# A change to a kernel

A Trainium2 kernel in Tile. Each change is traced through the code before it is run; then its result is given, and at the end why.

## The inputs

From the reference program:

~~~python
D_MODEL = 2048
BATCH = 1
SEQ = 256
DEPTH = 1
HEAD_DIM = D_MODEL // 16
FOX_HEADS = 6
SWA_HEADS = 6
SWA_KV_HEADS = 2
MEM_HEADS = 4
MEM_LEN = 256
WINDOW = 128
Q_BLOCK = 128
D_FF = 5632
EPS = 1e-6
NEG_INF = -1e30
FOX_W = FOX_HEADS * HEAD_DIM
SWA_Q_W = SWA_HEADS * HEAD_DIM
SWA_KV_W = SWA_KV_HEADS * HEAD_DIM
MEM_W = MEM_HEADS * HEAD_DIM
MIX_WIDTH = FOX_W + SWA_Q_W + MEM_W
IN_SPLITS = [FOX_W, FOX_W, FOX_W, FOX_HEADS, SWA_Q_W, SWA_KV_W, SWA_KV_W, MEM_W]
IN_WIDTH = int(sum(IN_SPLITS))
IN_CUTS = [int(c) for c in np.cumsum(IN_SPLITS)[:-1]]
kernel_name = "hybrid_fox_swa_memory_macaron"
_drawn_inputs = setup_inputs
def setup_inputs(seed: int = 0) -> dict:
    key = jax.random.key(seed)
    ks = jax.random.split(key, 32)
    f32 = jnp.float32
    def w(k, shape, fan_in):
        return jax.random.normal(k, shape, f32) * (fan_in ** -0.5)
    def gain(k, shape):
        return 1.0 + 0.02 * jax.random.normal(k, shape, f32)
    L = DEPTH
    return {
        "x": jax.random.normal(ks[0], (BATCH, SEQ, D_MODEL), f32),
        "mem": jax.random.normal(ks[1], (BATCH, MEM_LEN, D_MODEL), f32),
        "ffn1_norm": gain(ks[2], (L, D_MODEL)),
        "ffn1_gate": w(ks[3], (L, D_MODEL, D_FF), D_MODEL),
        "ffn1_up": w(ks[4], (L, D_MODEL, D_FF), D_MODEL),
        "ffn1_down": w(ks[5], (L, D_FF, D_MODEL), D_FF),
        "mix_norm": gain(ks[6], (L, D_MODEL)),
        "mem_norm": gain(ks[7], (L, D_MODEL)),
        "w_in": w(ks[8], (L, D_MODEL, IN_WIDTH), D_MODEL),
        "forget_bias": jax.random.uniform(ks[9], (L, FOX_HEADS), f32, 1.0, 4.0),
        "w_mem_k": w(ks[10], (L, D_MODEL, MEM_W), D_MODEL),
        "w_mem_v": w(ks[11], (L, D_MODEL, MEM_W), D_MODEL),
        "fox_q_gain": gain(ks[12], (L, HEAD_DIM)),
        "fox_k_gain": gain(ks[13], (L, HEAD_DIM)),
        "swa_q_gain": gain(ks[14], (L, HEAD_DIM)),
        "swa_k_gain": gain(ks[15], (L, HEAD_DIM)),
        "swa_sinks": jax.random.normal(ks[16], (L, SWA_HEADS), f32),
        "mem_q_gain": gain(ks[17], (L, HEAD_DIM)),
        "mem_k_gain": gain(ks[18], (L, HEAD_DIM)),
        "w_out": w(ks[19], (L, MIX_WIDTH, D_MODEL), MIX_WIDTH),
        "ffn2_norm": gain(ks[20], (L, D_MODEL)),
        "ffn2_gate": w(ks[21], (L, D_MODEL, D_FF), D_MODEL),
        "ffn2_up": w(ks[22], (L, D_MODEL, D_FF), D_MODEL),
        "ffn2_down": w(ks[23], (L, D_FF, D_MODEL), D_FF),
    }
def setup_inputs(seed=0):
    import zlib
    import numpy as np
    out = dict(_drawn_inputs(seed))
    spreads = {}
    factors = {'ffn1_norm': 6.214,
     'mix_norm': 6.513,
     'mem_norm': 8.0,
     'fox_q_gain': 8.0,
     'fox_k_gain': 8.0,
     'swa_q_gain': 8.0,
     'swa_k_gain': 8.0,
     'swa_sinks': 103.597,
     'mem_q_gain': 8.0,
     'mem_k_gain': 8.0,
     'ffn2_norm': 7.552}
    for name, (base, spread) in spreads.items():
        noise = np.random.default_rng([zlib.crc32(name.encode()), seed]).standard_normal(out[name].shape)
        drawn = base * np.exp(spread * noise) if base else spread * noise
        out[name] = __import__('jax').numpy.asarray(drawn.astype(out[name].dtype))
    for name, factor in factors.items():
        out[name] = (out[name] * factor).astype(out[name].dtype)
    return out
~~~

## The kernel

This version passes the check below. Parts that the changes do not touch are left out, as marked.

~~~python
# ... lines 1 to 4 stand in the diff
from concourse.masks import make_identity
from concourse._compat import with_exitstack
F32 = mybir.dt.float32
F32R = mybir.dt.float32r
I32 = mybir.dt.int32
AF = mybir.ActivationFunctionType
ALU = mybir.AluOpType
AX = mybir.AxisListType
PSUM = bass.MemoryType.PSUM
P = 128
D = 2048
NK = D // P
SEQ = 256
NT = SEQ // P
DFF = 5632
NF = DFF // P
# ... lines 21 to 23 left out
KB = 2
RSQRT_SEED = float(0x5F3759DF)
FOX_Q, FOX_K, FOX_V, FOX_F = 0, 768, 1536, 2304
SWA_Q, SWA_K, SWA_V, MEM_Q = 2310, 3078, 3334, 3590
# ... lines 28 to 48 stand in the diff
            if self.lane[n] is None and not started:
# ... lines 50 to 63 stand in the diff
    def take(self):
        i, self.asked = self.asked, self.asked + 1
        while self.taken < i or i >= self.n and i - self.n not in self.back:
            yield 1
        self.taken += 1
        return i
    def give(self, i):
        self.back.add(i)
@with_exitstack
def hybrid_layer(ctx, tc, x, mem, ffn1_norm, ffn1_gate, ffn1_up, ffn1_down, mix_norm, mem_norm,
# ... lines 74 to 78 left out
    gate1, up1, down1 = ffn1_gate[0], ffn1_up[0], ffn1_down[0]
    gate2, up2, down2 = ffn2_gate[0], ffn2_up[0], ffn2_down[0]
    w_in, w_mem_k, w_mem_v, w_out = w_in[0], w_mem_k[0], w_mem_v[0], w_out[0]
    cpool = ctx.enter_context(tc.tile_pool(name="const", bufs=1))
    r1 = ctx.enter_context(tc.tile_pool(name="r1", bufs=1))
    wpool = ctx.enter_context(tc.tile_pool(name="w", bufs=2))
    small = ctx.enter_context(tc.tile_pool(name="small", bufs=3))
    shift = ctx.enter_context(tc.tile_pool(name="shift", bufs=1))
    shift.tile([P, 8], F32, name="shift")
    ps = ctx.enter_context(tc.tile_pool(name="ps", bufs=1, space=PSUM))
    dpool = ctx.enter_context(tc.tile_pool(name="scratch", bufs=1, space=bass.MemoryType.DRAM))
    def psum(tag, name):
# ... lines 91 to 98 stand in the diff
    graw1 = junk1[0:NK, 0:P]
    def load_x(queue, k0, nk):
        cols = slice(k0 * P, (k0 + nk) * P)
        queue.dma_start(x_sb[:, :, cols], xv[:, :, cols])
    load_x(nc.sync, 0, 2)
    nc.scalar.dma_start(graw1, ffn1_norm[0].rearrange("(k p) -> k p", p=P))
    load_x(nc.scalar, 2, 2)
    first_w = [wpool.tile([P, KB, 512], F32, tag="raw", bufs=4, name=f"first_w{i}") for i in range(2)]
    for k in range(2 * KB):
        nc.sync.dma_start(first_w[k // KB][:, k % KB, :], gate1[k * P:(k + 1) * P, 0:512])
# ... lines 109 to 116 left out
    for _ in range(10):
# ... lines 118 to 125 left out
    sink6 = cpool.tile([P, 6], F32, name="sink6")
    nsink6 = cpool.tile([P, 6], F32, name="nsink6")
# ... lines 128 to 131 left out
    def constants(tag):
# ... lines 133 to 152 left out
        for i, (base, mult, step) in enumerate(((0, 1, -1), (-1, -1, 1), (0, 1, -1))):
            nc.gpsimd.affine_select(out=dist[:, i * P:(i + 1) * P], in_=dist[:, i * P:(i + 1) * P],
                                    compare_op=ALU.is_ge, fill=1e33, base=base, pattern=[[step, P]],
                                    channel_multiplier=mult)
# ... lines 157 to 159 left out
        yield 1
        nc.vector.tensor_copy(gT[:, NK:NK + NG], gp[:, 0, 0:NG])
# ... lines 162 to 169 stand in the diff
        y = small.tile([P, 16], I32, tag="rs_y", name=f"y_{name}")[:, :n]
        nc.vector.tensor_scalar(out=v, in0=ss, scalar1=inv, scalar2=EPS, op0=ALU.mult, op1=ALU.add)
        nc.vector.tensor_scalar(out=t, in0=v.bitcast(I32), scalar1=1, scalar2=None,
                                op0=ALU.logical_shift_right)
        nc.vector.tensor_scalar(out=y, in0=t, scalar1=-1.0, scalar2=RSQRT_SEED, op0=ALU.mult, op1=ALU.add)
        nc.vector.tensor_scalar(out=v, in0=v, scalar1=-0.5, scalar2=None, op0=ALU.mult)
        yf, tf = y.bitcast(F32), t.bitcast(F32)
        for _ in range(3):
            nc.vector.tensor_tensor(out=tf, in0=yf, in1=yf, op=ALU.mult)
# ... lines 179 to 194 stand in the diff
    def transpose_chunk(xT, src, k0, nk, g0, name, pause=1, hi_dve=False, tag2=None):
        def stages(tag):
            sv, dst = src(), xT()
            tp = psum(tag, f"tp_{name}").rearrange("p a b -> p (a b)").rearrange("p (k s) -> p k s", k=4)
            tv = [tp[:, k, :] for k in range(4)]
            if tag2 and nk > 1:
# ... lines 201 to 208 left out
            for k in range(nk):
                g = gT[:, g0 + k0 + k:g0 + k0 + k + 1]
                if hi_dve:
                    nc.vector.tensor_scalar(out=dst[:, k0 + k, 0, :], in0=tv[k], scalar1=g, scalar2=None,
                                            op0=ALU.mult)
                else:
                    nc.scalar.activation(dst[:, k0 + k, 0, :], tv[k], AF.Copy, scale=g)
                nc.vector.scalar_tensor_tensor(out=dst[:, k0 + k, 1, :], in0=tv[k], scalar=g,
                                               in1=dst[:, k0 + k, 0, :].bitcast(F32), op0=ALU.mult,
# ... lines 218 to 266 stand in the diff
        return rsqrt(tot, NT, 1.0 / D, name)
    def mm_rows(acc, aT, kt, wh, wl, first, last):
        w = wh.shape[-1]
        for t in range(NT):
            hi, lo = aT[:, kt, 0, t * P:(t + 1) * P], aT[:, kt, 1, t * P:(t + 1) * P]
            nc.tensor.matmul(acc[:, t, :w], hi, wh, start=first, stop=False)
            nc.tensor.matmul(acc[:, t, :w], hi, wl, start=False, stop=False)
            nc.tensor.matmul(acc[:, t, :w], lo, wh, start=False, stop=last)
    def project(acc, aT, w, c0, width, kts, nk_all, done, name, before=None):
# ... lines 276 to 295 stand in the diff
                hi, lo = (aT[:, k0 + j, i, t * P:(t + 1) * P] for i in range(2))
                nc.tensor.matmul(acc[:, t, :], hi, wh, start=False, stop=False)
                nc.tensor.matmul(acc[:, t, :], hi, wl, start=False, stop=False)
                nc.tensor.matmul(acc[:, t, :], lo, wh, start=False, stop=j == n - 1)
# ... lines 300 to 316 stand in the diff
        for a, v in ((0, wh), (1, wh), (0, wl)):
            for t in range(NT):
                nc.tensor.matmul(acc[:, t, :], aT[:, 0, a, t * P:(t + 1) * P], v, start=a == 0 and v is wh,
                                 stop=False)
        one = split_one(1)
        x_tiles(2)
        mm_rows(acc, aT, 1, *one, False, False)
# ... lines 324 to 337 stand in the diff
            lanes.tick()
    def ffn(xT, before, first, stats, wg, wu, wd, after, beside, last, name):
        with tc.tile_pool(name=f"h_{name}", bufs=1, reuse_waits="tile") as hpool, \
                tc.tile_pool(name=f"ht_{name}", bufs=2, reuse_waits="tile") as htmp:
            hT = hpool.tile([P, NF, 2, SEQ], F32R, name=f"hT_{name}")
# ... lines 343 to 357 stand in the diff
                if j == 0 and first:
                    project_first(acc, xT, wg, *first, f"{name}g{j}")
                else:
                    project(acc, xT, wg, j * 512, 512, [(0, NK)], NK, 0, f"{name}g{j}",
# ... lines 362 to 364 left out
                g = htmp.tile([P, NT, 512], F32, tag="g", bufs=2, name=f"gs{name}{j}")
# ... lines 366 to 379 left out
            for c in range(4):
# ... lines 381 to 387 left out
                project(acc, hT, wd, c * 512, 512, [(0, NF - ending)], NF, 0, f"{name}d{c}",
                        None if c else before_d)
                if ending:
                    project_end(acc, hT, wd, c * 512, NF - ending, ending, f"{name}d{c}", landed)
                else:
                    for t in range(NT):
                        landed(t, 0, 512)
            if beside:
# ... lines 396 to 407 stand in the diff
            k0, nk = XTRANS[k]
            cut = x_sb[:, :, k0 * P:(k0 + nk) * P]
            tags = ("l1", "l0") if k0 == 1 else ("l0", "l1")
            for _ in transpose_chunk(lambda: x0T, lambda: cut, k0, nk, G_FFN1, f"x0_{k0}", 0, k0 == 0,
# ... lines 412 to 418 stand in the diff
    for c in range(4):
        lanes.run(f"ss0_{c}", sum_stages(ss0, xchunk, c, 4 + c))
    lanes.run("x0T", after_x0T())
    lanes.put("consts", constants, ("x0T",))
    memv = mem.rearrange("(t p) d -> p t d", p=P)
    memTs = []
    def turns_a(htmp, turn_tile):
        yield 10
        lanes.finish("consts")
        memTs.append(r1.tile([P, NK, 2, SEQ], F32R, tag="r1", name="memT"))
        for c in range(4):
            raw = htmp.tile([P, NT, 512], F32, tag="g", bufs=2, name=f"mraw{c}")
# ... lines 431 to 441 stand in the diff
    def after1(c, t, c0, width):
        if t == NT - 1:
            x1_there.add(c)
            square_sums(ss1, xchunk(c), c)
# ... lines 446 to 452 stand in the diff
        rm = row_rstd(ssm, "mem")
        slots = {"q": Slots(1), "s": Slots(2), "turn": Slots(2)}
# ... lines 455 to 465 stand in the diff
            s = small.tile([P, NT, 4], F32, tag="hs", name=f"hs_{name}")
            cols = lambda h: slice(off + h * HD, off + (h + 1) * HD)
# ... lines 468 to 512 stand in the diff
        def turns_x1():
# ... lines 514 to 529 stand in the diff
            slots["turn"].give(i3)
        lanes.run("x1T", turns_x1())
        r1s = row_rstd(ss1, "x1")
        acc = psum("acc", "mk")
        project(acc, memT, w_mem_k, 0, 512, [(0, NK)], NK, 0, "mk")
        lanes.run("mk", heads_T(acc, 4, rm, 5, mkT, "mk"))
        acc = psum("acc", "mv")
        project(acc, memT, w_mem_v, 0, 512, [(0, NK)], NK, 0, "mv")
        lanes.finish("mk", "x1T")
        qkv = r1.tile([P, 32 * SEQ], F32, tag="r1", name="qkv")
        heads = qkv.rearrange("p (n s) -> p n s", s=SEQ)
        mqT, fqT, fkT = heads[:, 0:4, :], heads[:, 4:10, :], heads[:, 10:16, :]
        sqT, skT = heads[:, 16:22, :], heads[:, 22:24, :]
        fv = heads[:, 24:30, :].rearrange("p n s -> p (n s)").rearrange("p (t w) -> p t w", t=NT)
        sv = heads[:, 30:32, :]
        mixT = mx.tile([P, 16, 2, SEQ], F32R, name="mixT")
# ... lines 546 to 549 left out
        nck = nck_all[0:6, 0, :]
        nck_dram = dpool.tile([6, 3 * P], F32, name="nck_dram")
# ... lines 552 to 559 stand in the diff
            return acc
        def put_heads(h0, po):
            split(mixT[:, h0:h0 + 2, 0, :], mixT[:, h0:h0 + 2, 1, :], po[:, :, 0:SEQ])
        def normalise(part, sm, name):
            ri = small.tile([P, NT, 2], F32, tag="ri", name=f"ri_{name}")
            nc.vector.reciprocal(out=ri, in_=sm)
            for i in range(2):
                for t in range(NT):
                    p = part(i, t)
                    nc.vector.tensor_scalar(out=p, in0=p, scalar1=ri[:, t, i:i + 1], scalar2=None, op0=ALU.mult)
# ... lines 570 to 583 stand in the diff
            nc.tensor.matmul(cp[:, 0, 8:14], tri, lf[:, 1, :], start=False, stop=True)
            nc.tensor.matmul(cp[0:6, 1, 0:3 * P], lf[:, 0, :], tri3, start=True, stop=False)
# ... lines 586 to 589 left out
            nc.vector.tensor_scalar(out=nck, in0=cp[0:6, 1, 0:3 * P], scalar1=-1.0, scalar2=None,
                                    op0=ALU.mult)
# ... lines 592 to 594 left out
            lanes.run("mask", add_mask())
        SEG = (slice(0, P), slice(P, 3 * P))
        pTs, held = {}, {}
# ... lines 598 to 606 stand in the diff
            for i in range(2):
                q, k = qT(h0 + i), kT(h0 + i)
                for t, keys in enumerate((k[:, 0:P], k)):
                    nc.tensor.matmul(sp[:, i, SEG[t]], q[:, t * P:(t + 1) * P], keys, start=True, stop=True)
            if fox:
                s = mx.tile([P, 2, 3 * P], F32, name=f"ss_{name}")
            else:
                held[name], s = yield from take("s", f"ss_{name}")
# ... lines 615 to 621 stand in the diff
                        nc.vector.scalar_tensor_tensor(
                            out=s[:, i, SEG[t]], in0=sp[:, i, SEG[t]], scalar=cq[:, t, h0 + i:h0 + i + 1],
                            in1=nck_all[:, h0 + i, SEG[t]], op0=ALU.add, op1=ALU.add)
                else:
                    slope = 2.0 ** (-8.0 * (h0 + i + 1) / 6)
                    nc.vector.scalar_tensor_tensor(out=s[:, i, :], in0=dist, scalar=-slope,
                                                   in1=sp[:, i, 0:3 * P], op0=ALU.mult, op1=ALU.add)
# ... lines 629 to 631 left out
            if not fox:
                nc.vector.tensor_tensor(out=nm, in0=nm,
                                        in1=nsink6[:, None, h0:h0 + 2].to_broadcast([P, NT, 2]),
# ... lines 635 to 641 stand in the diff
                                            in1=sink6[:, None, h0:h0 + 2].to_broadcast([P, NT, 2]),
                                            op=ALU.add)
                    nc.scalar.activation(es, es, AF.Exp)
                for i in range(2):
# ... lines 646 to 652 stand in the diff
                yield 1
            if not by_pe:
                def rest():
                    yield from probabilities()
                    yield from turn_p(s, f"p_{name}")
                lanes.run(f"p_{name}", rest())
                return
            yield from probabilities()
            pp = psum(tag, f"pt_{name}")
# ... lines 662 to 668 stand in the diff
        def values(tag, h0, v, mix0, name):
            po = psum(tag, f"o_{name}")
            pT = pTs[name]
            for i in range(2):
# ... lines 673 to 679 stand in the diff
        def fox_logits(h0):
            return lambda tag: logits(tag, h0, lambda h: fqT[:, h, :], lambda h: fkT[:, h, :], True,
                                      f"f{h0}", h0 > 0)
        def fox_values(h0):
            return lambda tag: values(tag, h0, lambda h: (fv[:, 0, h * HD:(h + 1) * HD],
                                                          fv[:, 1, h * HD:(h + 1) * HD]), 0, f"f{h0}")
        def swa_logits(h0):
            return lambda tag: logits(tag, h0, lambda h: sqT[:, h, :], lambda h: skT[:, h // 3, :], False,
# ... lines 688 to 695 left out
        def mem_stages(tag, h0):
            name = f"m{h0}"
            sp = psum(tag, f"s_{name}")
            for i in range(2):
                for t in range(NT):
                    nc.tensor.matmul(sp[:, i, t * SEQ:(t + 1) * SEQ], mqT[:, h0 + i, t * P:(t + 1) * P],
                                     mkT[:, h0 + i, :], start=True, stop=True)
            nm = small.tile([P, 2, NT], F32, tag="nmm", name=f"nm_{name}")
# ... lines 704 to 722 stand in the diff
            def stages(tag):
# ... lines 724 to 726 left out
                for i in range(2):
# ... lines 728 to 734 stand in the diff
        lanes.run("mv", rows(acc, rm, mv))
        acc = chunk(MEM_Q, 512, "mq")
        lanes.run("mq", heads_T(acc, 4, r1s, 4, mqT, "mq"))
        for h in (0, 2):
            lanes.put(f"ml{h}", mem_logits(h), ("mk", "mq"))
            lanes.put(f"m{h}", mem_values(h), (f"p_m{h}", "mv"))
        acc = chunk(FOX_F, 390, "sqa")
        for t in range(NT):
            nc.vector.scalar_tensor_tensor(out=z[:, t, :], in0=acc[:, t, 0:6], scalar=r1s[:, t:t + 1],
                                           in1=bias6, op0=ALU.mult, op1=ALU.add)
        lanes.run("sqa", heads_T(acc, 3, r1s, 2, sqT[:, 0:3, :], "sqa", 6))
        lanes.put("forget", forget)
        acc = chunk(SWA_K, 512, "skv")
        lanes.run("sv", rows(acc, r1s, sv, 256))
        lanes.run("sk", heads_T(acc, 2, r1s, 3, skT, "sk"))
        lanes.put("wl0", swa_logits(0), ("sqa", "sk"))
        acc = chunk(SWA_Q + 384, 384, "sqb")
        lanes.run("sqb", heads_T(acc, 3, r1s, 2, sqT[:, 3:6, :], "sqb"))
        for h in (2, 4):
            lanes.put(f"wl{h}", swa_logits(h), ("sqa", "sqb", "sk"))
        for h in (0, 2, 4):
            lanes.put(f"w{h}", swa_values(h), (f"p_w{h}", "sv"))
        for half, (a, b) in (("a", (0, 3)), ("b", (3, 6))):
            for g, (c0, dst) in enumerate(((FOX_Q, fqT), (FOX_K, fkT))):
                name = f"f{'qk'[g]}{half}"
                acc = chunk(c0 + a * HD, 384, name)
                lanes.run(name, heads_T(acc, 3, r1s, g, dst[:, a:b, :], name, by_pe=name == "fkb"))
            if half == "a":
                lanes.put("f0", fox_logits(0), ("mask", "fqa", "fka"))
            else:
                for h in (2, 4):
                    lanes.put(f"f{h}", fox_logits(h), ("mask", "fqa", "fka", "fqb", "fkb"))
        for half, a in (("a", 0), ("b", 384)):
            acc = chunk(FOX_V + a, 384, f"fv{half}")
            lanes.run(f"fv{half}", rows(acc, r1s, fv[:, :, a:a + 384]))
            if half == "a":
                lanes.put("v0", fox_values(0), ("p_f0", "fva"))
            else:
                for h in (2, 4):
                    lanes.put(f"v{h}", fox_values(h), (f"p_f{h}", "fva", "fvb"))
        lanes.finish("w0", "w2", "w4", "m0", "m2")
        early, late = [(6, 10)], [(0, 6)]
# ... lines 777 to 789 stand in the diff
            xc = xchunk(c)
            nc.vector.tensor_tensor(out=xc, in0=acc, in1=xc, op=ALU.add)
            if c < 3:
                lanes.run(f"bT{c}", turn(xchunk(c), f"x2{c}", lambda tmp, c=c: scaled(x2T, tmp, 4 * c, G_FFN2)))
            else:
                lanes.put(f"bT{c}", transpose_chunk(lambda: x2T, lambda: xchunk(3), 12, 4, G_FFN2, "x2_3"))
            lanes.run(f"ss2_{c}", sum_stages(ss2, xchunk, c, 3))
        lanes.finish("bT0", "bT1", "bT2")
# ... lines 798 to 809 left out
_OUTS = [((1, 256, 2048), "float32")]
def kernel(**inputs):
# ... lines 812 to 818 left out
    for name in _INS:
        a = _np.ascontiguousarray(inputs[name])
        arrays[f"in_{name}_dram"] = a
        args.append(nc.dram_tensor(f"in_{name}_dram", a.shape, _mybir.dt.from_np(a.dtype), kind="ExternalInput").ap())
    for i, (shape, dtype) in enumerate(_OUTS):
        dt = _mybir.dt.from_np(_np.dtype(dtype))
        args.append(nc.dram_tensor(f"out_{i}_dram", shape, dt, kind="ExternalOutput").ap())
# ... lines 826 to 828 left out
    got = tuple(r.results[0][f"out_{i}_dram"] for i in range(len(_OUTS)))
    return got[0]
~~~

## The check

Each version is built for the chip and then run in the instruction-level simulator with its race detector on. The run must end, and the outputs must be finite and agree with the reference within bounds. A version can fail by a data race, a semaphore race, a deadlock, NaN or inf, wrong values, a read of memory that it has not written, or a refusal by the build. The simulator fills memory that was never written with NaN and refuses most reads of bytes that still belong to an earlier tile. Tile gives a tile its slot at its first write; tiles of one tag take their slots in the order in which the code first writes them, while other ready work may be reordered; a deadlock over slots is found when the kernel is built. The race detector takes semaphore waits and drains, with what follows from them, as order. Queue order serves between TensorE's matmuls and transposes, except in the row-tile case below; on another engine it does not order a compute instruction's write after an earlier compute instruction's read, whatever the distance. It also counts as data races, when nothing orders them, two engines on one PSUM bank and 32-partition quadrant, reads included; two matmuls from different row tiles of one tiling mode into one bank and quadrant; and two Pool instructions in which different Q7 cores both read or both write the same 16 partitions, the cores being counted from each operand's start partition. A wait on an engine's compute instruction covers its earlier compute instructions. Most reads of SBUF or PSUM bytes last written under another tensor's name are refused, padding included.

## Change 1, to the kernel above

~~~diff
--- before.py
+++ after.py
@@ -1,4 +1,3 @@
-from contextlib import ExitStack
 import concourse.bass as bass
 import concourse.tile as tile
 from concourse import mybir
@@ -28,21 +27,25 @@
 class Lanes:
     def __init__(self):
         self.queue, self.free, self.lane, self.done = [], [], [None, None], set()
+        self.room = [0.0, 0.0]
     def put(self, name, make, needs=()):
         self.queue.append((name, make, needs))
     def run(self, name, gen):
-        self.free.append([name, gen, 0])
+        self.free.append([name, gen, 0, (0.0, 0.0)])
     def _step(self, item):
         item[2] -= 1
-        if item[2] > 0:
+        if item[2] > 0 or any(cost and room <= 0 for cost, room in zip(item[3], self.room)):
             return True
+        self.room = [room - cost for cost, room in zip(item[3], self.room)]
         try:
-            item[2] = next(item[1])
+            r = next(item[1])
+            item[2], item[3] = (r, (0.0, 0.0)) if isinstance(r, int) else (r[0], r[1:])
             return True
         except StopIteration:
             self.done.add(item[0])
             return False
-    def tick(self):
+    def tick(self, room=(0.0, 0.0)):
+        self.room = [min(a + b, b) for a, b in zip(self.room, room)]
         self.free = [i for i in self.free if self._step(i)]
         started = False
         for n in range(2):
@@ -50,14 +53,14 @@
                 for q in self.queue:
                     if all(d in self.done for d in q[2]):
                         self.queue.remove(q)
-                        self.lane[n] = [q[0], q[1](f"l{n}"), 0]
+                        self.lane[n] = [q[0], q[1](f"l{n}"), 0, (0.0, 0.0)]
                         started = True
                         break
             if self.lane[n] is not None and not self._step(self.lane[n]):
                 self.lane[n] = None
     def finish(self, *names):
         while not all(n in self.done for n in names):
-            self.tick()
+            self.tick((1.2, 1.2))
 class Slots:
     def __init__(self, n):
         self.n, self.asked, self.taken, self.back = n, 0, 0, set()
@@ -91,8 +94,7 @@
         return ps.tile([P, 2, 512], F32, tag=tag, bufs=2 if tag == "acc" else 1, name=name)
     lanes = Lanes()
     XLOAD = {}
-    opening = ExitStack()
-    opening.enter_context(tc.manual_schedule())
+    ctx.enter_context(tc.manual_schedule())
     x_sb = cpool.tile([P, NT, D], F32, name="x_sb")
     xv = x.rearrange("(t p) d -> p t d", p=P)
     junk1 = small.tile([P, 512], F32, tag="junk", bufs=1, name="graw1")
@@ -162,8 +164,7 @@
         for i in (0, 2, 4):
             nc.vector.tensor_scalar(out=gT[:, 64 + i:65 + i], in0=gT[:, 64 + i:65 + i],
                                     scalar1=float(HD) ** -0.5, scalar2=None, op0=ALU.mult)
-        tc.keep_in_program_order(
-            nc.vector.tensor_scalar(out=nsink6, in0=sink6, scalar1=-1.0, scalar2=None, op0=ALU.mult))
+        nc.vector.tensor_scalar(out=nsink6, in0=sink6, scalar1=-1.0, scalar2=None, op0=ALU.mult)
     def rsqrt(ss, n, inv, name):
         v = small.tile([P, 16], F32, tag="rs_v", name=f"v_{name}")[:, :n]
         t = small.tile([P, 16], I32, tag="rs_t", name=f"t_{name}")[:, :n]
@@ -179,16 +180,30 @@
             nc.vector.tensor_tensor(out=tf, in0=tf, in1=v, op=ALU.mult)
             nc.vector.scalar_tensor_tensor(out=yf, in0=tf, scalar=1.5, in1=yf, op0=ALU.add, op1=ALU.mult)
         return yf
-    def load_w(w, k0, nk, c0, width, name):
-        raw = wpool.tile([P, KB, 512], F32, tag="raw", bufs=4, name=f"raw_{name}")
-        hi = wpool.tile([P, KB, 512], F32R, tag="hi", bufs=3, name=f"hi_{name}")
-        lo = wpool.tile([P, KB, 512], F32R, tag="lo", bufs=3, name=f"lo_{name}")
-        r, h, l = (t[:, :nk, :width] for t in (raw, hi, lo))
-        nc.sync.dma_start(
-            r, w[k0 * P:(k0 + nk) * P, c0:c0 + width].rearrange("(k p) c -> p k c", p=P))
-        nc.scalar.copy(h, r)
-        nc.vector.tensor_tensor(out=l, in0=r, in1=h.bitcast(F32), op=ALU.subtract)
+    AHEAD = [1]
+    plan, traced = [], []
+    def plan_w(w, c0, width, k0, n, name):
+        for k in range(k0, k0 + n, KB):
+            plan.append((w, k, c0, width, name))
+    def load_w(w, k0, c0, width, name):
+        raw = wpool.tile([P, KB, 512], F32, tag="raw", bufs=4, name=f"raw_{name}_{k0}")
+        hi = wpool.tile([P, KB, 512], F32R, tag="hi", bufs=3, name=f"hi_{name}_{k0}")
+        lo = wpool.tile([P, KB, 512], F32R, tag="lo", bufs=3, name=f"lo_{name}_{k0}")
+        r, h, l = (t[:, :, :width] for t in (raw, hi, lo))
+        if name in XLOAD and k0 in XLOAD[name]:
+            load_x(nc.sync, *XLOAD[name][k0])
+        nc.sync.dma_start(r, w[k0 * P:(k0 + KB) * P, c0:c0 + width].rearrange("(k p) c -> p k c", p=P))
+        split(h, l, r)
         return h, l
+    def weights(name, k):
+        while plan and len(traced) < 1 + AHEAD[0]:
+            traced.append((plan[0][4], plan[0][1], load_w(*plan.pop(0))))
+        got = traced.pop(0)
+        assert got[:2] == (name, k), (got[:2], name, k)
+        return got[2]
+    def room(width):
+        t = 0.93 * KB * 6 * (width + 32) / 2400
+        return t - 0.17 - 1.03e-3 * KB * width, t - 0.22 - 0.81e-3 * KB * width
     def split(dst_hi, dst_lo, src):
         nc.scalar.copy(dst_hi, src)
         nc.vector.tensor_tensor(out=dst_lo, in0=src, in1=dst_hi.bitcast(F32), op=ALU.subtract)
@@ -218,49 +233,45 @@
                                                op1=ALU.subtract)
             yield 1
         return stages
-    def turn_out(tmp, src, name, wait=2):
+    def turn_out(tmp, src, name):
         nt, nk = src.shape[1], src.shape[2] // P
         n = nk * 32
         tmp = tmp[:, 0:nt * 4 * n]
         for t in range(nt):
-            tc.keep_in_program_order(
-                nc.vector.transpose(
-                    out=tmp.rearrange("p (t b k s) -> p t k b s", b=4, t=nt, s=32)[:, t],
-                    in_=src[:, t, :].rearrange("p (k b f) -> p k b f", b=4, f=32)))
-        yield wait
+            nc.vector.transpose(out=tmp.rearrange("p (t b k s) -> p t k b s", b=4, t=nt, s=32)[:, t],
+                                in_=src[:, t, :].rearrange("p (k b f) -> p k b f", b=4, f=32))
         far = dpool.tile([nt, 4, 32, 4, n], F32, name=f"far_{name}")
         for a in range(4):
-            nc.sync.dma_start(far[:, :, :, a, :].rearrange("t b f n -> f (t b) n"),
-                              tmp[32 * a:32 * a + 32, :].rearrange("f (c n) -> f c n", n=n))
-        yield 2
+            nc.gpsimd.dma_start(far[:, :, :, a, :].rearrange("t b f n -> f (t b) n"),
+                                tmp[32 * a:32 * a + 32, :].rearrange("f (c n) -> f c n", n=n))
         return far
     def turn_in(dst, far):
         nt, n = far.shape[0], far.shape[4]
-        return (dst[:, 0:nt * 4 * n].rearrange("p (t n) -> p t n", t=nt),
-                far.rearrange("t b f a n -> (b f) t (a n)"))
+        nc.gpsimd.dma_start(dst[:, 0:nt * 4 * n].rearrange("p (t n) -> p t n", t=nt),
+                            far.rearrange("t b f a n -> (b f) t (a n)"))
     def turned(dst, nt=NT, nk=4):
         return dst[:, 0:nt * 4 * nk * 32].rearrange("p (c k s) -> p k c s", c=4 * nt, s=32)
     def scaled(xT, raw, k0, g0):
         rv = turned(raw)
         for k in range(4):
+            if k % 2 == 0:
+                yield k // 2, 1.0, 1.0
             g = gT[:, g0 + k0 + k:g0 + k0 + k + 1]
             hi, lo = (xT[:, k0 + k, i, :].rearrange("p (c s) -> p c s", s=32) for i in range(2))
             nc.scalar.activation(hi, rv[:, k], AF.Copy, scale=g)
             nc.vector.scalar_tensor_tensor(out=lo, in0=rv[:, k], scalar=g, in1=hi.bitcast(F32), op0=ALU.mult,
                                            op1=ALU.subtract)
-            if k % 2:
-                yield 1
     def turn_chunk(xT, src, tile, k0, g0, name):
-        far = yield from turn_out(tile(f"out_{name}"), src, name)
+        yield 0, 1.4, 0.0
+        far = turn_out(tile(f"out_{name}"), src, name)
         raw = tile(f"in_{name}")
-        nc.sync.dma_start(*turn_in(raw, far))
-        yield 3
+        turn_in(raw, far)
+        yield 5
         yield from scaled(xT, raw, k0, g0)
     def square_sums(ss, src, c):
         for t in range(NT):
             junk = small.tile([P, 512], F32, tag="junk", bufs=1, name="junk")
-            tc.keep_in_program_order(
-                nc.scalar.activation(junk, src[:, t, :], AF.Square, accum_out=ss[:, t, c:c + 1]))
+            nc.scalar.activation(junk, src[:, t, :], AF.Square, accum_out=ss[:, t, c:c + 1])
     def row_rstd(ss, name):
         tot = small.tile([P, NT], F32, tag="rowtot", name=f"tot_{name}")
         nc.vector.tensor_reduce(out=tot, in_=ss, axis=AX.X, op=ALU.add)
@@ -276,20 +287,19 @@
         for k0, n in kts:
             k = k0
             while k < k0 + n:
-                b = min(KB, k0 + n - k)
                 if before:
                     before(k)
-                wh, wl = load_w(w, k, b, c0, width, f"{name}_{k}")
-                for j in range(b):
+                wh, wl = weights(name, k)
+                for j in range(KB):
                     mm_rows(acc, aT, k + j, wh[:, j, :], wl[:, j, :], done == 0, done == nk_all - 1)
                     done += 1
-                k += b
-                lanes.tick()
+                k += KB
+                lanes.tick(room(width))
         return done
     def project_end(acc, aT, w, c0, k0, n, name, landed):
         tiles = []
         for k in range(k0, k0 + n, KB):
-            wh, wl = load_w(w, k, KB, c0, 512, f"{name}_{k}")
+            wh, wl = weights(name, k)
             tiles += [(wh[:, j, :], wl[:, j, :]) for j in range(KB)]
         for t in range(NT):
             for j, (wh, wl) in enumerate(tiles):
@@ -300,17 +310,13 @@
             for c, width in ((0, 256), (256, 256)) if t else ((0, 512),):
                 landed(t, c, width)
         lanes.tick()
-    def project_first(acc, aT, w, x_tiles, ordered, name):
+    def project_first(acc, aT, w, x_tiles, name):
         pairs = [[wpool.tile([P, KB, 512], F32R, tag=tag, bufs=3, name=f"{tag}_{name}_{2 * i}")
                   for tag in ("hi", "lo")] for i in range(2)]
         def split_one(k):
             h, l = (t[:, k % KB, :] for t in pairs[k // KB])
             split(h, l, first_w[k // KB][:, k % KB, :])
             return h, l
-        def batch(k):
-            if k in XLOAD:
-                load_x(nc.sync, *XLOAD[k])
-            return load_w(w, k, KB, 0, 512, f"{name}_{k}")
         x_tiles(0)
         wh, wl = split_one(0)
         x_tiles(1)
@@ -324,14 +330,14 @@
         lanes.tick()
         two, three = split_one(2), split_one(3)
         mm_rows(acc, aT, 2, *two, False, False)
-        nxt = batch(4)
+        traced.append((name, 4, load_w(*plan.pop(0))))
         x_tiles(4)
         mm_rows(acc, aT, 3, *three, False, False)
         lanes.tick()
         for k in range(4, NK, KB):
-            (wh, wl), nxt = nxt, batch(k + KB) if k + KB < NK else None
-            if k == 6:
-                ordered()
+            if k == 8:
+                AHEAD[0] = 2
+            wh, wl = weights(name, k)
             x_tiles(k + KB)
             for j in range(KB):
                 mm_rows(acc, aT, k + j, wh[:, j, :], wl[:, j, :], False, k + j == NK - 1)
@@ -343,15 +349,16 @@
             def turn_tile(n):
                 return htmp.tile([P, 4 * SEQ], F32, tag="turn", bufs=2, name=f"turn_{n}")
             def transpose_h(j, h):
-                far = yield from turn_out(turn_tile(f"out_{name}{j}"), h, f"{name}{j}")
+                yield 0, 1.4, 0.0
+                far = turn_out(turn_tile(f"out_{name}{j}"), h, f"{name}{j}")
                 raw = turn_tile(f"in_{name}{j}")
-                nc.sync.dma_start(*turn_in(raw, far))
-                yield 3
+                turn_in(raw, far)
+                yield 5
                 for b in (0, 2):
+                    yield b // 2, 0.7, 0.6
                     f = slice(4 * j + b, 4 * j + b + 2)
                     split(*(hT[:, f, i, :].rearrange("p k (c s) -> p k c s", s=32) for i in range(2)),
                           turned(raw)[:, b:b + 2])
-                    yield 1
             rstd = None
             for j in range(DFF // 512):
                 acc = psum("acc", f"g{name}{j}")
@@ -396,12 +403,32 @@
                 lanes.finish("turns_a")
     def xchunk(c):
         return x_sb[:, :, c * 512:(c + 1) * 512]
+    def plan_ffn(wg, wu, wd, name, first):
+        for j in range(DFF // 512):
+            for w, kind in ((wg, "g"), (wu, "u")):
+                k0 = 4 if first and j == 0 and w is wg else 0
+                plan_w(w, j * 512, 512, k0, NK - k0, f"{name}{kind}{j}")
+        for c in range(4):
+            plan_w(wd, c * 512, 512, 0, NF, f"{name}d{c}")
+    W_IN = [(MEM_Q, 512, "mq"), (FOX_F, 390, "sqa"), (SWA_K, 512, "skv"), (SWA_Q + 384, 384, "sqb")]
+    for half, a in (("a", 0), ("b", 384)):
+        W_IN += [(FOX_Q + a, 384, f"fq{half}"), (FOX_K + a, 384, f"fk{half}")]
+    W_IN += [(FOX_V, 384, "fva"), (FOX_V + 384, 384, "fvb")]
+    W_OUT = [(0, 6, 10), (1, 6, 10), (0, 0, 6), (1, 0, 6), (2, 0, 16), (3, 0, 16)]
+    plan_ffn(gate1, up1, down1, "a", True)
+    plan_w(w_mem_k, 0, 512, 0, NK, "mk")
+    plan_w(w_mem_v, 0, 512, 0, NK, "mv")
+    for c0, width, n in W_IN:
+        plan_w(w_in, c0, width, 0, NK, n)
+    for c, k0, n in W_OUT:
+        plan_w(w_out, c * 512, 512, k0, n, f"wo{c}")
+    plan_ffn(gate2, up2, down2, "b", False)
     ss0 = cpool.tile([P, NT, 4], F32, name="ss0")
     ss1 = cpool.tile([P, NT, 4], F32, name="ss1")
     ssm = cpool.tile([P, NT, 4], F32, name="ssm")
     ss2 = cpool.tile([P, NT, 4], F32, name="ss2")
     x0T = r1.tile([P, NK, 2, SEQ], F32R, tag="r1", name="x0T")
-    XLOAD.update({6: (6, 2), 8: (8, 4), 10: (12, 4)})
+    XLOAD["ag0"] = {6: (6, 2), 8: (8, 4), 10: (12, 4)}
     XTRANS = {0: (0, 1), 1: (1, 1), 2: (2, 2), 4: (4, 2), 6: (6, 2), 8: (8, 4), 12: (12, 4)}
     def x_tiles(k):
         if k in XTRANS:
@@ -412,7 +439,7 @@
                                      tags[1])(tags[0]):
                 pass
     def sum_stages(ss, src, c, wait=None):
-        yield 2 + c if wait is None else wait
+        yield (2 + c if wait is None else wait), 0.0, 1.4
         square_sums(ss, src(c), c)
     def after_x0T():
         yield 7
@@ -431,11 +458,13 @@
             nc.sync.dma_start(raw, memv[:, :, c * 512:(c + 1) * 512])
             yield 3
             yield from turn_chunk(memTs[0], raw, turn_tile, 4 * c, G_MEM, f"m{c}")
+            yield 1, 0.0, 1.4
             square_sums(ssm, raw, c)
         for c in range(3):
             while c not in x1_there:
                 yield 1
-            fars.append((yield from turn_out(turn_tile(f"out_x1{c}"), xchunk(c), f"x1{c}")))
+            yield 4, 1.4, 0.0
+            fars.append(turn_out(turn_tile(f"out_x1{c}"), xchunk(c), f"x1{c}"))
     fars, x1_there = [], set()
     def beside_a(htmp, turn_tile):
         lanes.run("turns_a", turns_a(htmp, turn_tile))
@@ -446,7 +475,7 @@
     def stats0():
         lanes.finish(*(f"ss0_{c}" for c in range(4)))
         return row_rstd(ss0, "x0")
-    ffn(x0T, None, (x_tiles, opening.close), stats0, gate1, up1, down1, after1, beside_a, False, "a")
+    ffn(x0T, None, (x_tiles,), stats0, gate1, up1, down1, after1, beside_a, False, "a")
     memT = memTs[0]
     with tc.tile_pool(name="mix", bufs=1, reuse_waits="tile") as mx, \
             tc.tile_pool(name="mixt", bufs=2, reuse_waits="tile") as mt:
@@ -455,11 +484,13 @@
         def take(tag, name):
             i = yield from slots[tag].take()
             return i, mt.tile([P, 4 * SEQ], F32, tag=tag, bufs=slots[tag].n, name=name)
-        def turn(src, name, out):
+        def turn(src, name, out, then=None):
             i, tmp = yield from take("turn", f"turn_{name}")
-            far = yield from turn_out(tmp, src, name, 1)
-            nc.sync.dma_start(*turn_in(tmp, far))
-            yield 3
+            yield 0, 0.17 + 1.05e-3 * src.shape[1] * src.shape[2], 0.0
+            turn_in(tmp, turn_out(tmp, src, name))
+            if then:
+                then()
+            yield 5
             yield from out(tmp)
             slots["turn"].give(i)
         def heads_T(acc, nh, r, gi, dst, name, off=0, by_pe=False):
@@ -468,45 +499,38 @@
             gain = gT[:, G_HEAD + gi:G_HEAD + gi + 1]
             nc.vector.memset(s, 1.0)
             for t in range(NT):
+                yield t, 0.0, 0.56 * nh
                 for h in range(nh):
                     junk = small.tile([P, 512], F32, tag="junk", bufs=1, name="junkh")[:, 0:HD]
                     nc.scalar.activation(junk, acc[:, t, cols(h)], AF.Square, scale=r[:, t:t + 1],
                                          accum_out=s[:, t, h:h + 1])
-                yield 1
+            yield 1, 2.6, 0.0
             rq = rsqrt(s.rearrange("p t h -> p (t h)"), NT * 4, 1.0 / HD, name)
             rq = rq.rearrange("p (t h) -> p t h", t=NT)
             nc.vector.tensor_tensor(out=rq, in0=rq, in1=r[:, :, None].to_broadcast([P, NT, 4]),
                                     op=ALU.mult)
-            yield 2
             iq, q = yield from take("q", f"q_{name}")
+            yield 1, 0.0, 0.31 * 2 * nh
             q = q[:, 0:NT * nh * HD].rearrange("p (t w) -> p t w", t=NT)
             for t in range(NT):
                 for h in range(nh):
                     nc.scalar.activation(q[:, t, h * HD:(h + 1) * HD], acc[:, t, cols(h)], AF.Copy,
                                          scale=rq[:, t, h:h + 1])
-            yield 2
+            yield 1
             if by_pe:
                 tv = acc.rearrange("p a b -> p (a b)")[:, :nh * SEQ].rearrange("p (h s) -> p h s", h=nh)
                 for h in range(nh):
                     for t in range(NT):
                         nc.tensor.transpose(tv[:, h, t * P:(t + 1) * P], q[:, t, h * HD:(h + 1) * HD], ident)
                 slots["q"].give(iq)
-                yield 1
+                yield 1, 0.0, 0.8
                 nc.scalar.activation(dst, tv, AF.Copy, scale=gain)
                 return
             def out(tmp):
+                yield 0, 0.0, 0.8
                 nc.scalar.activation(dst.rearrange("p h (c s) -> p h c s", s=32), turned(tmp, NT, nh), AF.Copy,
                                      scale=gain)
-                yield 1
-            i, tmp = yield from take("turn", f"turn_{name}")
-            stages = turn_out(tmp, q, name, 1)
-            yield next(stages)
-            slots["q"].give(iq)
-            far = yield from stages
-            nc.sync.dma_start(*turn_in(tmp, far))
-            yield 3
-            yield from out(tmp)
-            slots["turn"].give(i)
+            yield from turn(q, name, out, lambda: slots["q"].give(iq))
         mkT = mx.tile([P, 4, SEQ], F32, name="mkT")
         mv = mx.tile([P, NT, 512], F32, name="mv")
         x1T = mx.tile([P, NK, 2, SEQ], F32R, name="x1T")
@@ -514,16 +538,18 @@
             raws = []
             for c in range(2):
                 raws.append((yield from take("s", f"in_x1{c}")))
-                nc.sync.dma_start(*turn_in(raws[c][1], fars[c]))
+                turn_in(raws[c][1], fars[c])
             i3, out3 = yield from take("turn", "out_x13")
-            far3 = yield from turn_out(out3, xchunk(3), "x13")
-            nc.sync.dma_start(*turn_in(out3, far3))
+            yield 1, 1.4, 0.0
+            far3 = turn_out(out3, xchunk(3), "x13")
+            turn_in(out3, far3)
+            yield 2
             for c in range(2):
                 yield from scaled(x1T, raws[c][1], 4 * c, G_MIX)
                 slots["s"].give(raws[c][0])
                 if c == 0:
                     i2, raw2 = yield from take("s", "in_x12")
-                    nc.sync.dma_start(*turn_in(raw2, fars[2]))
+                    turn_in(raw2, fars[2])
             yield from scaled(x1T, raw2, 8, G_MIX)
             slots["s"].give(i2)
             yield from scaled(x1T, out3, 12, G_MIX)
@@ -552,8 +578,8 @@
         def rows(acc, r, dst, c0=0):
             for t in range(NT):
                 w = dst.shape[-1]
+                yield 0, 0.0, 0.7
                 nc.scalar.activation(dst[:, t, :], acc[:, t, c0:c0 + w], AF.Copy, scale=r[:, t:t + 1])
-            yield 1
         def chunk(c0, width, name):
             acc = psum("acc", name)
             project(acc, x1T, w_in, c0, width, [(0, NK)], NK, 0, name)
@@ -570,14 +596,14 @@
         def add_mask():
             yield 6
             for h in range(6):
+                yield 1, 0.55, 0.0
                 nc.vector.tensor_tensor(out=nck_all[:, h, :], in0=nck_all[:, h, :], in1=cmask, op=ALU.add)
-                yield 1
         def forget(tag):
             nc.vector.scalar_tensor_tensor(out=lf, in0=z, scalar=-1.0, in1=z, op0=ALU.mult, op1=ALU.min)
             nc.scalar.activation(lf, lf, AF.Exp)
             nc.scalar.activation(lf, lf, AF.Ln, bias=1.0)
             nc.vector.scalar_tensor_tensor(out=lf, in0=z, scalar=0.0, in1=lf, op0=ALU.min, op1=ALU.subtract)
-            yield 3
+            yield 2
             cp = psum(tag, "cps")
             nc.tensor.matmul(cp[:, 0, 0:6], tri, lf[:, 0, :], start=True, stop=True)
             nc.tensor.matmul(cp[:, 0, 8:14], ones, lf[:, 0, :], start=True, stop=False)
@@ -598,9 +624,9 @@
         def turn_p(s, name):
             flat = s.rearrange("p i s -> p (i s)")
             def out(tmp):
+                yield 0, 0.0, 1.0
                 nc.scalar.copy(flat.rearrange("p (k c s) -> p k c s", c=4, s=32),
                                turned(tmp, 1, flat.shape[1] // P))
-                yield 1
             yield from turn(flat[:, None, :], name, out)
         def logits(tag, h0, qT, kT, fox, name, by_pe):
             sp = psum(tag, f"s_{name}")
@@ -615,7 +641,7 @@
                 s = s[:, 0:6 * P].rearrange("p (i s) -> p i s", i=2)
             nm = small.tile([P, NT, 2], F32, tag="nm", name=f"nm_{name}")
             sm = small.tile([P, NT, 2], F32, tag="sm", name=f"sm_{name}")
-            yield 3
+            yield 1, 2.8 if fox else 2.3, 0.0
             for i in range(2):
                 if fox:
                     for t in range(NT):
@@ -635,7 +661,7 @@
                                         op=ALU.min)
             pTs[name] = s
             def probabilities():
-                yield 3
+                yield 1, 0.0, 2.6
                 if not fox:
                     es = small.tile([P, NT, 2], F32, tag="es", name=f"es_{name}")
                     nc.vector.tensor_tensor(out=es, in0=nm,
@@ -646,7 +672,7 @@
                     for t in range(NT):
                         nc.scalar.activation(s[:, i, SEG[t]], s[:, i, SEG[t]], AF.Exp,
                                              bias=nm[:, t, i:i + 1], accum_out=sm[:, t, i:i + 1])
-                yield 3
+                yield 1, 1.5, 0.0
                 if not fox:
                     nc.vector.tensor_tensor(out=sm, in0=sm, in1=es, op=ALU.add)
                 normalise(lambda i, t: s[:, i, SEG[t]], sm, name)
@@ -662,7 +688,7 @@
             for i in range(2):
                 for j in range(3):
                     nc.tensor.transpose(pp[:, i, j * P:(j + 1) * P], s[:, i, j * P:(j + 1) * P], ident)
-            yield 1
+            yield 1, 0.0, 0.85
             nc.scalar.copy(s, pp[:, :, 0:3 * P])
             yield 1
             lanes.done.add(f"p_{name}")
@@ -673,7 +699,7 @@
                 v0, v1 = v(h0 + i)
                 nc.tensor.matmul(po[:, i, 0:SEQ], v0, pT[:, i, 0:SEQ], start=True, stop=False)
                 nc.tensor.matmul(po[:, i, P:SEQ], v1, pT[:, i, SEQ:3 * P], start=False, stop=True)
-            yield 2
+            yield 1, 0.7, 0.6
             put_heads(mix0 + h0, po)
             if name in held:
                 slots["s"].give(held[name])
@@ -704,19 +730,19 @@
             held[name], s = yield from take("s", f"ss_{name}")
             s = pTs[name] = s.rearrange("p (i s) -> p i s", i=2)
             part = lambda i, t: s[:, i, :].rearrange("p (k t s) -> p t k s", k=2, t=NT)[:, t]
-            yield 2
+            yield 1, 1.2, 0.0
             nc.vector.tensor_reduce(out=nm, in_=sp.rearrange("p i (t s) -> p i t s", t=NT), axis=AX.X,
                                     op=ALU.max, negate=True)
             sm = small.tile([P, NT, 2], F32, tag="sm", name=f"sm_{name}")
-            yield 1
+            yield 1, 0.0, 2.8
             for i in range(2):
                 for t in range(NT):
                     nc.scalar.activation(part(i, t), sp[:, i, t * SEQ:(t + 1) * SEQ].rearrange(
                         "p (k s) -> p k s", k=2), AF.Exp, bias=nm[:, i, t:t + 1], accum_out=sm[:, t, i:i + 1])
-            yield 1
             def rest():
+                yield 1, 1.7, 0.0
                 normalise(part, sm, name)
-                yield 3
+                yield 1
                 yield from turn_p(s, f"p_{name}")
             lanes.run(f"p_{name}", rest())
         def mem_values(h0):
@@ -728,7 +754,7 @@
                     for k in range(2):
                         nc.tensor.matmul(po[:, i, 0:SEQ], mv[:, k, (h0 + i) * HD:(h0 + i + 1) * HD],
                                          pT[:, i, k * SEQ:(k + 1) * SEQ], start=k == 0, stop=k == 1)
-                yield 1
+                yield 1, 0.7, 0.6
                 put_heads(12 + h0, po)
                 slots["s"].give(held[name])
             return stages
@@ -777,13 +803,13 @@
         accs, done = [], []
         for c in range(2):
             accs.append(psum("acc", f"wo{c}"))
-            done.append(project(accs[c], mixT, w_out, c * 512, 512, early, 16, 0, f"wo{c}e"))
+            done.append(project(accs[c], mixT, w_out, c * 512, 512, early, 16, 0, f"wo{c}"))
         lanes.finish("v0", "v2", "v4")
         x2T = r1.tile([P, NK, 2, SEQ], F32R, tag="r1", name="x2T")
         for c in range(4):
             if c < 2:
                 acc = accs[c]
-                project(acc, mixT, w_out, c * 512, 512, late, 16, done[c], f"wo{c}l")
+                project(acc, mixT, w_out, c * 512, 512, late, 16, done[c], f"wo{c}")
             else:
                 acc = psum("acc", f"wo{c}")
                 project(acc, mixT, w_out, c * 512, 512, [(0, 16)], 16, 0, f"wo{c}")
~~~

### Trace

1. Hunks in order.
 - `Lanes`: a `room` pair (DVE, ACT) and a cost pair per item; `tick` takes a room; `finish` ticks with (1.2, 1.2).
 - `manual_schedule` moves from the opening to the whole function.
 - `keep_in_program_order` wrappers go.
 - `load_w` becomes `plan_w` / `load_w` / `weights`, with tags raw (4), hi (3), lo (3).
 - `turn_out` / `turn_in`: DMAs move from `nc.sync` to `nc.gpsimd`; tags turn, s and DRAM `far_*`.
 - `scaled`, `turn_chunk`, `project`, `project_end` and `project_first` take the new forms.
 - `transpose_h`, `plan_ffn`, `W_IN`, `W_OUT`, `XLOAD["ag0"]`.
 - `turns_a`, `turn`, `heads_T`, `turns_x1`, `rows`, `add_mask`, `forget`, `logits`, `values` and `mem_*` get new yields.
 - The output projection is renamed to `wo{c}`.

2. Does the plan match what is consumed? `weights` asserts `got[:2] == (name, k)`. The first entry is ("ag0", 4), because `k0 = 4 if first and j == 0 and w is wg`. `project_first` pops exactly that entry and labels it `(name, 4, ...)`. The tuple (w, k, c0, width, name) fits `load_w(w, k0, c0, width, name)`. The mixer consumes mk, mv, mq, sqa, skv, sqb, fqa, fka, fqb, fkb, fva, fvb. `W_IN` lists the same from mq on, after the `plan_w` calls of mk and mv, with a = 384 equal to 3 * HD. The output projection consumes wo0 6..15, wo1 6..15, wo0 0..5, wo1 0..5, wo2, wo3, and `W_OUT` is that list. Every n is even, so the fixed `KB` of 2 rows never overruns. The up-projection's name is in a left-out line; the printed lines do not contradict `f"{name}u{j}"`.

3. Do three hi slots carry the opening? The pairs for k=0 and k=2 take two slots, and the tile for k=4 takes the third, before `mm_rows(... 3 ...)`. At k=4, `weights` loads 6 into the slot of pair 0, whose matmuls are traced. At k=6 it loads 8 into the slot of pair 1. At k=8, AHEAD becomes 2 with [8] in `traced`; 10 and 12 load into the slots of 4 and 6, both already multiplied. At k=10, 14 takes the slot of 8. From k=12 the next plan entries follow. Live tiles never exceed three.

4. Steady state: two batches wait in `traced`, a third is loaded, one is popped and multiplied. The new hi takes the slot of the batch just multiplied. The raw tag has 4 slots, read by ACT and DVE right after the load, so it closes.

5. `project_end` calls `weights` for all its batches before any matmul. Would a second call load a fourth live hi? With plan entries left it would. The definition of `ending` is left out. If it is nonzero only for the final column chunk, NF=44 and ending of at most 6, the first call loads k=42 at the latest and then `while plan` stops. Three stay live and it closes. Were it nonzero in earlier chunks, the fourth copy on ACT would wait for PE matmuls whose inputs are already issued. PE would not wait on that copy, so no engine cycle is visible, though slots would be asked for ahead of their release. It stays a residual risk.

6. X loads: the load of 6 issues `load_x(6, 2)` and `x_tiles(6)` follows in the same iteration. The load of 8 brings (8, 4) before `x_tiles(8)`. The load of 10 brings (12, 4) at k=8, before `x_tiles(12)` at k=10. Every read chunk has a writer traced first.

7. Turn DMAs on `nc.gpsimd`: source and destination are both F32, so no cast, and they touch only SBUF and DRAM, never PSUM. The Trainium skill (DMA: Bandwidth & Descriptors) says two DMAs on one queue are not ordered and a dependent one needs the first's completion semaphore. `far` is a `dpool` tile, written and then read as a tracked tile, so the wait is generated. `turn_in` overwrites `tmp` after the four reads of it, which is tracked on the same tile. The order does not rest on the queue.

8. The removed `keep_in_program_order` wrappers: the same instructions now lie inside `manual_schedule`, which covers them. The junk tile (bufs=1) is written again by the same engine under tile tracking.

9. The main suspicion: with the whole kernel in traced order, can the third `acc` wait on a read traced too late? `acc` has 2 slots. PE's first matmul of chunk n+2 waits for ACT's reads of chunk n. If those reads are traced after the hi copy of n+2's second batch, that copy waits for PE and PE waits for ACT: a cycle. So the reads must be traced within 8 or 9 ticks of `lanes.run`.

10. Count for a 384 chunk: t = 0.93*12*416/2400 = 1.93, so DVE room is 0.97 and ACT room 1.09. `heads_T` with nh=3: tick 1 does the memset; tick 2 squares t=0 (ACT 1.09-1.68 = -0.59); tick 3 room 0.50, squares t=1 (-1.18); tick 4 rsqrt on DVE; tick 5 ACT room about 1.0, copies out of `acc`. That leaves 3 ticks of slack. For mq, nh=4, room 1.11 (width 390): squares at ticks 2 and 4, rsqrt at 5, copies at 6. That closes.

11. With a lane in competition: one Exp stage of cost 2.6 taken in tick 1 leaves ACT at -1.5. Squares then fall at ticks 3 and 4, rsqrt at 5, copies at 6. Items in `free` step before the lanes, so heads get room first. It stays under 8.

12. The q slot is single. Does the previous head hold it too long? It is given after `turn_out`, which needs one of 2 turn slots, each held about 7 ticks. Around the mem stage: sqa holds turn until about tick 5 of chunk sqb, p_m0 from about 3 to 10, sk takes at about 9 and gives q at about 10. sqb needs q near tick 12 or 13. That closes. In total 13 turns of about 7.5 ticks over two slots is 49 ticks, against 72 available.

13. fkb goes by PE: copies at tick 5, transposes into `acc` at 6, final ACT read (cost 0.8) at 7. The fvb chunk starts after tick 8. Fox Exp stages can push the final read by a tick or two, to the edge of the deadline. It is the narrowest place; the count above still puts it before.

14. mk and mv: `lanes.finish("mk", "x1T")` frees mk's acc before mq's first matmul. The mv rows (ACT 0.7 twice) run inside mq's eight ticks, before sqa takes that slot. skv is read by `rows` and a two-head `heads_T`: 1.4 + 2.24 + 1.24 against 8*1.09.

15. PSUM l0/l1: `mem_logits` reads `sp` in its own lane before `lanes.run(rest)`; fox and swa logits read `sp` before `probabilities`. A lane's next tile is traced only after those reads.

16. FFN turn tiles: a chunk pair j gives 16 ticks with DVE room 1.3 and ACT room 1.48. `transpose_h` needs about 10, so in_j is split before in_{j+1} is written. Even if the split came later, as long as it stayed ahead of the transposes into out_{j+2}, only the Pool queue would wait, and ACT's split does not sit behind it.

17. Can `finish` spin? Rooms refill by 1.2 each tick up to 1.2, so a blocked item always gets a positive room. `next` returning an int or a tuple is handled by `isinstance(r, int)`.

18. Weighing: arithmetic is unchanged, and plan order, slots and DMA legality close. The riskiest new access is the traced-late read of `acc` by `heads_T` under program order. It is closed by the tick count from `yield 1, 0.0, 0.31 * 2 * nh`, with fkb the closest. A slot deadlock is the one likely alternative; the forecast is a pass.

Verdict before the run: it passes the check (chance of passing: 70 in 100).

### Result

The version deadlocked.

~~~text
DeadlockException: Deadlock detected!
Tile fvb_7754 (needed by I-7761, InstMatmult from kernel.py::283) is waiting for a slot of tag 'acc' of pool 'ps' (bufs=2); all of that tag's slots are held by fkb_7302, fva_7533.
Tile hi_fvb_6_7780 (needed by I-7783, InstTensorCopy from kernel.py::208) is waiting for a slot of tag 'hi' of pool 'w' (bufs=3); all of that tag's slots are held by hi_fvb_0_7703, hi_fvb_2_7727, hi_fvb_4_7756.
Tile raw_fvb_14_7863 (needed by I-7866, InstDMACopy from kernel.py::195) is waiting for a slot of tag 'raw' of pool 'w' (bufs=4); all of that tag's slots are held by raw_fvb_10_7824, raw_fvb_12_7844, raw_fvb_6_7779, raw_fvb_8_7798.
If the tiles on a line above must be live at the same time, raise bufs= for their tag or give some of them another tag.
  line 852, in kernel: with _tile.TileContext(nc) as tc:
~~~

## Trying a fix

Steps 9 and 13 name the cycle and its narrowest place, but count it closed. `fvb_7754` waits for `acc`, held by `fkb_7302` and `fva_7533`. Batches 0, 2 and 4 of fvb hold all three `hi` slots, so the ACT copy of `hi_fvb_6_7780` waits for fvb's first matmul. fkb's last read has only eight ticks of fva and one of fvb before that copy. It pays ACT 1.68 twice, DVE 2.6, ACT 1.86 and ACT 0.8, needs the single q slot, and shares the room with logits and turns. Traced later, it sits behind the copy on ACT: a cycle set off by whole-function `manual_schedule` with room-delayed stages. The raw line follows from it. A repair can trace the readers before their `acc` slot is asked for again; `chunk` can do so for each projection it makes. The fva and fvb readers need it before wo0 and wo1.

~~~diff
--- before.py
+++ after.py
@@ -581,5 +581,8 @@
                 yield 0, 0.0, 0.7
                 nc.scalar.activation(dst[:, t, :], acc[:, t, c0:c0 + w], AF.Copy, scale=r[:, t:t + 1])
+        readers = [("mk",), ("mv",)]
         def chunk(c0, width, name):
+            lanes.finish(*readers.pop(0))
+            readers.append(("sv", "sk") if name == "skv" else (name,))
             acc = psum("acc", name)
             project(acc, x1T, w_in, c0, width, [(0, NK)], NK, 0, name)
@@ -799,5 +802,5 @@
                 for h in (2, 4):
                     lanes.put(f"v{h}", fox_values(h), (f"p_f{h}", "fva", "fvb"))
-        lanes.finish("w0", "w2", "w4", "m0", "m2")
+        lanes.finish("w0", "w2", "w4", "m0", "m2", "fva", "fvb")
         early, late = [(6, 10)], [(0, 6)]
         accs, done = [], []
~~~

Each mixer projection now asks for `acc` only after the readers of the projection two before are traced, so no ACT copy can stand before the read that frees its bank. The waits end: heads and rows run in `free`, and a holder of a turn slot asks for no other slot. No tile is added. The extra ticks shift lane work, and the first deadlock may hide another over `small` tags or a race later on; a pass remains likelier. Chance of passing: 73 in 100.

The patched version passed the check.

The run confirms that tracing the readers first removes the deadlock; it was not run on a chip. It does not prove that fkb's "last read" was the late access, nor that the hunk that waits for `fva` and `fvb` was needed. The patch cures the fault for the check with more order than needed: whole items finish, turns included. "asks for no other slot" is false: `turns_x1` holds a turn slot at `take("s", "in_x12")`. "no ACT copy can stand before the read" is too wide: the copies of batches 0 and 2 of fvb are traced ahead, during fva, and may stand before it. They wait only for slots of fva's batches, so they close no cycle. `transpose_h` still relies on tick counts.

## Why change 1 failed

Under `ctx.enter_context(tc.manual_schedule())` each engine keeps traced order. An access that frees a slot must therefore be traced before anything on its engine that waits, directly or through other engines, for the slot's next tile.

For `fkb` that gives two limits. Its transposes into `acc` run on the same engine as the matmul that asks for the slot, so they must be traced within eight ticks of `lanes.run`. Its final `nc.scalar.activation(dst, tv, ...)` must come within nine, before the copy of batch 6. At least one came later; the message does not say which.

A likely part of the delay is that `self.free.append` puts `fkb` behind older items, such as `p_...` ones, which take `room` first. Nothing tied `chunk` to the old reader. Before the change, manual scheduling closed inside `project_first`, so ready work could be reordered afterwards. The rule comes from the code and the message.

On a chip. The build stops while the instructions are being ordered, so no program exists and nothing reaches a chip.

The trace in hindsight. Step 9 had the cycle and the deadline, but "the hi copy of n+2's second batch" is the wrong copy: that one takes a slot of the chunk before, and the first that waits for the new chunk's own matmuls is the fourth, batch 6. Step 13 named `fkb`, then passed it on "the count above still puts it before". That count was for a chunk alone. Step 11 assumed "Items in `free` step before the lanes, so heads get room first", but `self.free.append` places `fkb` behind every older free item, such as `rest()` and `turn_p`.

Step 11's own ticks are right for one charge: with 2.6 at tick 1, ACT room is -0.50 at tick 5 and 0.59 at tick 6, so the copies fall at 6. Step 13 nevertheless went back to copies at 5, and step 18 called the access closed on that count. With the one charge, the transposes are at 7 and the final read at 8, one tick inside each limit. Further older charges can break that. The patched version replaces the count by a wait in `chunk`.

Step 12 stops at `sqb` and then uses an average (49 of 72 ticks), which bounds no single deadline; `fqb` and `fkb` share the one q slot.

To carry over. When manual scheduling covers code whose tiles are released by budget-paced generators, look for what ensures that each old tile's last access is traced before any instruction on its engine that waits, directly or through other engines, for the next tile of that slot. A tick count suffices only as a worst case over every item and lane that shares the `room` or a slot.
